# A change to a kernel

A Trainium2 kernel in raw Bass. Each change is traced through the code before it is run; then its result is given, and at the end why.

## The inputs

From the reference program:

~~~python
D_MODEL = 2048
BATCH = 1
SEQ = 256
DEPTH = 1
EPS = 1e-6
CHUNK = 128
A_GROUPS = 8
A_WIDTH = 1024
A_GROUP_DIM = A_WIDTH // A_GROUPS
B_WIDTH = 1024
SHORT_CONV = 3
ATTN_HEADS = 8
ATTN_HEAD_DIM = 128
C_WIDTH = ATTN_HEADS * ATTN_HEAD_DIM
IDX_HEADS = 16
IDX_HEAD_DIM = 64
TOPK_MAX = 256
Q_BLOCK = 128
NUM_BUCKETS = 32
MAX_DISTANCE = 128
NEG_INF = -1e30
SECTION_SIZES = (
    A_WIDTH, A_WIDTH, A_WIDTH,
    B_WIDTH, B_WIDTH, B_WIDTH, B_WIDTH,
    C_WIDTH, C_WIDTH, C_WIDTH, C_WIDTH,
    IDX_HEADS * IDX_HEAD_DIM, IDX_HEAD_DIM, IDX_HEADS,
    D_MODEL, D_MODEL, D_MODEL,
)
IN_COLS = 18512
kernel_name = "hybrid_gated_sgu_shortconv_dsa"
_drawn_inputs = setup_inputs
def setup_inputs(seed: int = 0) -> dict:
    key = jax.random.key(seed)
    ks = jax.random.split(key, 14)
    f32 = jnp.float32
    nrm = lambda k, shape, s: jax.random.normal(k, shape, f32) * s
    return {
        "x": nrm(ks[0], (BATCH, SEQ, D_MODEL), 1.0),
        "norm_g": 1.0 + nrm(ks[1], (DEPTH, D_MODEL), 0.02),
        "w_in": nrm(ks[2], (DEPTH, D_MODEL, IN_COLS), D_MODEL ** -0.5),
        "a_ws": nrm(ks[3], (DEPTH, A_GROUPS, CHUNK, CHUNK), CHUNK ** -0.5),
        "a_b": 1.0 + nrm(ks[4], (DEPTH, A_GROUPS, CHUNK), 0.1),
        "b_conv": nrm(ks[5], (DEPTH, SHORT_CONV, B_WIDTH), SHORT_CONV ** -0.5),
        "p_a": nrm(ks[6], (DEPTH, A_WIDTH, D_MODEL), A_WIDTH ** -0.5),
        "p_b": nrm(ks[7], (DEPTH, B_WIDTH, D_MODEL), B_WIDTH ** -0.5),
        "p_c": nrm(ks[8], (DEPTH, C_WIDTH, D_MODEL), C_WIDTH ** -0.5),
        "w_o": nrm(ks[9], (DEPTH, D_MODEL, D_MODEL), D_MODEL ** -0.5),
        "rel_bias": nrm(ks[10], (NUM_BUCKETS, ATTN_HEADS), 0.5),
        "final_g": 1.0 + nrm(ks[11], (D_MODEL,), 0.02),
    }
def setup_inputs(seed=0):
    import zlib
    import numpy as np
    out = dict(_drawn_inputs(seed))
    spreads = {}
    factors = {'norm_g': 3.01, 'final_g': 8.444, 'a_b': 5.079, 'rel_bias': 4.338}
    for name, (base, spread) in spreads.items():
        noise = np.random.default_rng([zlib.crc32(name.encode()), seed]).standard_normal(out[name].shape)
        drawn = base * np.exp(spread * noise) if base else spread * noise
        out[name] = __import__('jax').numpy.asarray(drawn.astype(out[name].dtype))
    for name, factor in factors.items():
        out[name] = (out[name] * factor).astype(out[name].dtype)
    return out
~~~

## The kernel

This version passes the check below. Parts that the changes do not touch are left out, as marked.

~~~python
from contextlib import ExitStack
import concourse.bass as bass
from concourse import mybir
F32 = mybir.dt.float32
F32R = mybir.dt.float32r
ACT = mybir.ActivationFunctionType
ALU = mybir.AluOpType
AX_X = mybir.AxisListType.X
P = 128
SEQ = 256
D = 2048
T = SEQ // P
KD = D // P
WIDTH = 1024
KW = WIDTH // P
HEADS = 8
IDX_HEADS = 16
IDX_DIM = 64
TOPK = 64
# ... lines 20 to 25 stand in the diff
TAKEN = -3e38
SCALE = float(P) ** -0.5
WARM_UP = 14
PIECES = [(0, 256), (256, 512), (512, 1024), (1024, 1536), (1536, 2048)]
N = 512
RING = 4
KS = 2
# ... lines 33 to 56 left out
CH1, CH2, CH3, CH4, CH5, CH6, CH7, CHP, CHO = 0, 4, 12, 14, 18, 26, 34, 36, 48
Q, K, V, BG, BX, BZ = 0, 2, 4, 6, 8, 10
EARLY = 12
CZ, IQ, BC, AZ, YB, AU, AV, GB, GC, GA = 0, 2, 2, 2, 2, 4, 6, 6, 10, 14
KEEP = 18
# ... lines 62 to 67 stand in the diff
    x_v = x[0].rearrange("(t p) d -> p t d", p=P)
    out_v = out[0].rearrange("(t p) d -> p t d", p=P)
    with ExitStack() as ctx:
        def sb(name, shape, dt=F32):
            return ctx.enter_context(nc.sbuf_tensor(name, shape, dt))
        def sem(name):
            return ctx.enter_context(nc.semaphore(name))
# ... lines 75 to 79 left out
        guard = nc.sbuf_tensor("early", [P, T, EARLY * N], F32)
        early = guard.__enter__()
        guard.__exit__(None, None, None)
        yh = sb("yh", [P, 3 * KW, SEQ], F32R)
        yl = sb("yl", [P, 3 * KW, SEQ], F32R)
        keep = sb("keep", [P, T, KEEP * N])
        ws_t = sb("ws_t", [P, KW, P])
        ident = sb("ident", [P, P])
        flip_s = sb("flip_s", [P, P])
        ik_t = sb("ik_t", [P, SEQ])
        iw = sb("iw", [P, T, IDX_HEADS])
        ab_t = sb("ab_t", [P, KW])
        conv_t = sb("conv_t", [P, TAPS, KW])
        stats = sb("stats", [P, 48])
        psum = ctx.enter_context(nc.psum_tensor("psum", [P, 8, N], F32))
        acc = [psum[:, t] for t in range(T)]
        bank = [psum[:, 2 + i] for i in range(6)]
        acc_p = [[psum[:, T * b + t] for t in range(T)] for b in range(3)]
        bank_m = [psum[:, 6 + i] for i in range(2)]
        def section(buf, slot, n=2):
            return buf[:, :, slot * N:(slot + n) * N]
        def chunk(buf, slot, t):
            return buf[:, t, bass.ds(slot * N, N)]
        def block(buf, slot, i):
# ... lines 104 to 109 stand in the diff
        g_t = early[:, 1, 2 * N:2 * N + KD]
        one = early[:, 1, 3 * N:3 * N + 1]
        one_root = early[:, 1, 3 * N + 1:3 * N + 2]
        ikw_acc = psum[0:IKW, 2, 0:SEQ]
# ... lines 114 to 120 left out
        onehot = early[0:BUCKETS, 0, 2560:2560 + SKEW]
        rel = early[0:BUCKETS, 0, 3072:3072 + HEADS]
        table = early[0:HEADS, 0, 3584:3584 + SKEW]
        iw_n = early[:, 0, 4096:4096 + T * IDX_HEADS]
        iw_s = early[IDX_DIM:IKW, 0, 4608:4608 + SEQ]
        bias = keep[:, 0, 8 * N:12 * N].rearrange("p (h s) -> p h s", h=HEADS)
# ... lines 127 to 143 stand in the diff
        part = section(keep, 1, 1)
        x_o = section(keep, 2, 4)
        fg_all = keep[:, 0, 10 * N:14 * N]
# ... lines 147 to 150 left out
        x_loaded = [sem(f"x_loaded{i}") for i in range(len(PIECES))]
# ... lines 152 to 157 left out
        tile0_done = sem("tile0_done")
        evac = [sem(f"evac{t}") for t in range(T)]
        sq_done, var_done, root_done = sem("sq_done"), sem("var_done"), sem("root_done")
        norm_step = sem("norm_step")
        const_ready, gt_done, gt_ready = sem("const_ready"), sem("gt_done"), sem("gt_ready")
        diag_ready, row_done, ik_ready = sem("diag_ready"), sem("row_done"), sem("ik_ready")
        xt_done, hh_ready, hl_ready = sem("xt_done"), sem("hh_ready"), sem("hl_ready")
        iws_ready, iwt_done, iw_ready = sem("iws_ready"), sem("iwt_done"), sem("iw_ready")
# ... lines 166 to 182 stand in the diff
        xo_ready = [sem(f"xo_ready{t}") for t in range(T)]
        xf_ready, inv_ready, stored = sem("xf_ready"), sem("inv_ready"), sem("stored")
        y_ready = [sem(f"y_ready{n}") for n in ("_vector", "_scalar")]
        half_done, y_stored = sem("half_done"), sem("y_stored")
        rest_ready, last_ready = sem("rest_ready"), sem("last_ready")
        block_ = ctx.enter_context(nc.Block())
        @block_.sync
        def _(sp):
# ... lines 191 to 217 left out
            first = SUB1 + 2 * SUB
            for col, count in PHASE1[1:] + PHASE2 + PHASE3 + PHASE4 + PHASE5 + PHASE6 + PHASE7:
# ... lines 220 to 222 left out
                first += SUB * count
            with sp.Fori(0, 4) as j:
                for b in range(3):
# ... lines 226 to 232 stand in the diff
                for g in range(SUB):
                    load(SUBO + SUB * j + g, (SUB1 + g) % RING, KS * g, w_o_v, N * j)
            sp.wait_ge(merge_ready, 4 * T)
            sp.dma_start(fg_all, final_g.unsqueeze(0).to_broadcast([P, D])).then_inc(fg_loaded, 16)
            for i in range(2):
                half = slice(i * WIDTH, (i + 1) * WIDTH)
                sp.wait_ge(y_ready[i], 2)
                sp.dma_start(out_v[:, 0, half], y_out[:, 0, half]).then_inc(stored, 16)
# ... lines 241 to 246 left out
        def _(pool):
            pool.memset(ident[:], 0.0).then_inc(ident_ready, 1)
            pool.wait_ge(ident_ready, 1)
            pool.affine_select(out=ident[:], in_=ident[:], compare_op=ALU.not_equal, fill=1.0, base=0,
                               pattern=[[-1, P]], channel_multiplier=1).then_inc(ident_ready, 1)
            pool.wait_ge(x_loaded[2], 16)
            pool.dma_start(rel, rel_bias).then_inc(small_loaded, 16)
            pool.dma_start(small[0:KW], a_b[0]).then_inc(small_loaded, 16)
            pool.dma_start(small[KW:KW + TAPS * KW], b_conv[0].rearrange("r (k c) -> (r k) c", c=P)).then_inc(small_loaded, 16)
            pool.dma_start(onehot, buckets).then_inc(small_loaded, 16)
            pool.dma_start(flip_s[:], flip).then_inc(small_loaded, 16)
            pool.dma_start(ws_s.rearrange("p (g s) -> p g s", g=KW), a_ws[0].rearrange("g t s -> t g s")).then_inc(small_loaded, 16)
# ... lines 259 to 281 stand in the diff
                    c = slice(j * N, (j + 1) * N)
                    pool.wait_ge(xo_ready[t], j + 1)
                    pool.tensor_tensor(y_out[:, t, c], x_o[:, t, c], fg_all[:, c], ALU.mult).then_inc(xf_ready, 1)
        @block_.scalar
        def _(act):
            def split(n, slot, turn, width=KS * N):
                act.wait_ge(raw_loaded[slot], 16 * (turn + 1))
# ... lines 289 to 298 left out
            def square(t, i):
                half = slice(i * WIDTH, (i + 1) * WIDTH)
# ... lines 301 to 353 left out
            act.copy(iw[:], bank[5][:, 0:T * IDX_HEADS].rearrange("p (t h) -> p t h", t=T)).then_inc(iw_ready, 1)
            act.wait_ge(table_stored, 16)
            def relus(i):
                act.wait_ge(index_done, i + 1)
                act.wait_ge(score_step, 4 * i + 1)
                for h in range(2):
# ... lines 360 to 372 stand in the diff
                        move(CH2 + c, chunk(early, c, 0))
                    split_ahead(SUB2, c, SUB, g)
            index_chunk(0, False, False)
# ... lines 376 to 385 left out
            with act.Fori(0, 4) as c:
                for g in range(SUB):
                    if g == SUB - 1:
                        move(CH4 + c, chunk(early, BX + c, 0))
                    split_ahead(SUB4, c, SUB, g)
# ... lines 391 to 415 stand in the diff
                        move(CH5 + c, chunk(keep, AZ + c, 0))
                    split_ahead(SUB5, c, SUB, g)
            for c in range(3):
# ... lines 419 to 421 left out
            act.wait_ge(evac[1], CH6)
            act.wait_ge(evac[0], CH6)
            act.activation(section(keep, AZ), section(keep, AZ), ACT.Silu).then_inc(silu_ready, 1)
# ... lines 425 to 435 stand in the diff
            for c in range(3):
                mixing_chunk(c)
            with act.Fori(3, 8) as c:
                mixing_chunk(c)
# ... lines 440 to 456 stand in the diff
            act.wait_ge(evac[0], CHP)
            act.wait_ge(evac[1], CHP)
            def high_merged(j, i):
                act.wait_ge(mt_done, 2 * j + i + 1)
                act.copy(hh[:, bass.ds(4 * j + 2 * i, 2)], bank_m[i].rearrange("p (k t) -> p k t", k=2)).then_inc(mh_ready, 1)
            def outputs(j, first):
                for n in range(3 * SUBP):
                    if n % SUBP == 0:
                        gate = (GC, GA, GB)[n // SUBP]
                        here = keep[:, :, bass.ds((gate + j) * N, N)]
# ... lines 467 to 501 left out
            for i in (2, 3):
                here = y_out[:, 0, i * N:(i + 1) * N]
# ... lines 504 to 514 left out
        def _(dve):
# ... lines 516 to 574 left out
            def scores(i):
                for h in range(2):
                    dve.wait_ge(relu_ready, 2 * i + h + 1)
                    for t, s in enumerate((slice(0, P), slice(P, 384))):
                        if t == 0:
# ... lines 580 to 587 stand in the diff
                        move(0, SUB2 + SUB * c + g, chunk(early, c, 1))
# ... lines 589 to 604 stand in the diff
                    dve.wait_ge(top_step, 2 * n + 1)
                    dve.match_replace(score[:, s], top8[:, t], score[:, s], TAKEN).then_inc(top_step, 1)
# ... lines 607 to 610 left out
            dve.tensor_scalar(mask, score, 0.5 * TAKEN, NEG, ALU.is_gt, ALU.mult).then_inc(mask_ready, 1)
# ... lines 612 to 616 left out
            dve.wait_ge(evac[0], CH5)
            dve.wait_ge(evac[1], CH5)
# ... lines 619 to 625 stand in the diff
                                         bias_m[:, bass.ds(v, 1)].rearrange("p a s -> p (a s)"),
                                         ALU.mult, ALU.add).then_inc(soft_step, 1)
                dve.wait_ge(soft_step, 4 * v + 1)
                dve.reduce_max(tmp2[:, 0:1], logit[:, 0:P], AX_X).then_inc(soft_step, 1)
# ... lines 630 to 714 stand in the diff
                    split_ahead(SUB7, c, SUB, g)
            def low_merged(j, i):
                dve.wait_ge(mh_ready, 2 * j + i + 1)
                here = bass.ds(4 * j + 2 * i, 2)
                dve.tensor_tensor(hl[:, here], bank_m[i].rearrange("p (k t) -> p k t", k=2), hh[:, here].bitcast(F32),
                                  ALU.subtract).then_inc(ml_ready, 1)
            def outputs(j, first):
                for n in range(3 * SUBP):
                    if n in (2, 3) and not first:
                        low_merged(j - 1, n - 2)
                    if n % SUBP == SUBP - 1:
                        b = n // SUBP
                        gate = (GC, GA, GB)[b]
                        dst = merged if b == 0 else part
# ... lines 729 to 743 left out
            def residual(j, t):
                here = x_o[:, t, bass.ds(j * N, N)]
# ... lines 746 to 823 left out
        def _(pe):
# ... lines 825 to 841 left out
            def transpose(dst, src, order=ident):
                return pe.transpose(dst, src, order[:])
# ... lines 844 to 858 left out
            def first_product():
# ... lines 860 to 870 left out
                for j in range(KS):
                    for t in range(T):
                        mm = pe.matmul(acc[t], hl[:, j, t * P:(t + 1) * P], w_h[:, j], start=False, stop=False)
# ... lines 874 to 882 left out
            for k in range(KD):
# ... lines 884 to 889 left out
                mm = pe.matmul(ikw_acc, w_h, hl[:, k], start=False, stop=k == KD - 1)
# ... lines 891 to 898 left out
            for i in range(2):
                for j in range(4):
                    mm = transpose(bank[2 + i][:, j * P:(j + 1) * P], ws_s[:, (4 * i + j) * P:(4 * i + j + 1) * P])
# ... lines 902 to 904 left out
            for t in range(T):
                mm = pe.transpose(bank[5][:, t * IDX_HEADS:(t + 1) * IDX_HEADS], iw_s[:, t * P:(t + 1) * P],
                                  ident[IDX_DIM:IKW, IDX_DIM:IKW])
            mm.then_inc(iwt_done, 1)
            with pe.Fori(1, 4) as c:
                for g in range(SUB):
                    product(SUB1 + SUB * c + g, (SUB1 + g) % RING, g, g == SUB - 1, hh, hl, KS * g, CH1 + c, free=evac)
# ... lines 912 to 938 stand in the diff
                for g in range(SUB):
                    product(SUB3 + SUB * c + g, (SUB1 + g) % RING, g, g == SUB - 1, hh, hl, KS * g, CH3 + c, free=evac)
            with pe.Fori(0, 4) as c:
# ... lines 942 to 987 stand in the diff
                attention_chunk(c)
            def mixing_chunk(c):
                i = first_visit(c)
# ... lines 991 to 1029 stand in the diff
                    for k in range(2):
                        for t in range(T):
                            mm = transpose(bank_m[i][:, (2 * k + t) * P:(2 * k + t + 1) * P],
                                           merged[:, t, (2 * i + k) * P:(2 * i + k + 1) * P])
                    mm.then_inc(mt_done, 1)
# ... lines 1035 to 1062 left out
            for i in range(2):
                cols, dst = slice(i * SEQ, (i + 1) * SEQ), psum[:, i, 0:SEQ]
                for k in range(RING * KS, KD):
                    slot, j = (SUB1 + k // KS) % RING, k % KS
# ... lines 1067 to 1069 left out
                    mm = pe.matmul(dst, hl[:, k, P:], w_h, start=False, stop=k == KD - 1)
                    if i == 1 and k % KS == KS - 1:
                        mm.then_inc(sub_used, 1)
                if i == 0:
# ... lines 1074 to 1082 stand in the diff
    eye = np.eye(P, dtype=np.float32)
    dist = np.maximum(SEQ - 1 - np.arange(SKEW), 0)
    exact = BUCKETS // 2
# ... lines 1086 to 1092 stand in the diff
    from concourse.bass_utils import run_bass_kernel_spmd
    nc = bacc.Bacc("TRN2", target_bir_lowering=False, num_devices=1)
    arrays = {name: np.ascontiguousarray(inputs[name]) for name in _INS}
# ... lines 1096 to 1101 left out
~~~

## The check

Each version is built for the chip and then run in the instruction-level simulator with its race detector on. The run must end, and the outputs must be finite and agree with the reference within bounds. A version can fail by a data race, a semaphore race, a deadlock, NaN or inf, wrong values, a read of memory that it has not written, or a refusal by the build. The simulator fills memory that was never written with NaN and refuses most reads of bytes that still belong to an earlier tile.

## Change 1, to the kernel above

~~~diff
--- before.py
+++ after.py
@@ -20,6 +20,8 @@
 BUCKETS = 32
 MAX_DISTANCE = 128
 TAPS = 3
+TURN = 32
+QUARTERS = P // TURN
 SKEW = 3 * P
 EPS = 1e-6
 NEG = -1e30
@@ -62,6 +64,9 @@
 def trunk(nc, x, norm_g, w_in, a_ws, a_b, b_conv, p_a, p_b, p_c, w_o, rel_bias, final_g,
           flip, buckets, out):
     table_dram = nc.dram_tensor("bias_table", (HEADS, SKEW), F32).ap()
+    iq_away, prob_away = (nc.dram_tensor(f"{n}_away", (P, w), F32).ap() for n, w in (("iq", SEQ), ("prob", 384)))
+    qk_away, cg_away = (nc.dram_tensor(f"{n}_away", (P, 2 * SEQ), F32).ap() for n in ("qk", "cg"))
+    yc_away, ya_away = (nc.dram_tensor(f"{n}_away", (T, P, P), F32).ap().rearrange("t c s -> c t s") for n in ("yc", "ya"))
     rows = lambda w: w.rearrange("(k p) n -> p k n", p=P)
     w_in_v, w_o_v = rows(w_in[0]), rows(w_o[0])
     p_v = [rows(p_c[0]), rows(p_a[0]), rows(p_b[0])]
@@ -104,6 +109,18 @@
             return buf[:, :, bass.ds(slot * N + i * P, P)]
         def blk(ap):
             return ap.rearrange("p (a c) -> p a c", c=P)
+        def blocks(ap):
+            return ap.rearrange("p t (j b) -> p t j b", b=TURN)
+        def turned(ap):
+            return ap.rearrange("p (j b t) -> p t j b", j=QUARTERS, b=TURN)
+        def mirrored(ap):
+            return turned(ap)[:, :, :, ::-1]
+        def by_token(ap):
+            return ap.rearrange("p (c t) -> p t c", c=P)
+        def branch_pair(i):
+            slot, first = ((CZ, 0), (YB, 2 * KW), (AU, KW))[i // 4]
+            k = 2 * (i % 4)
+            return first + k, keep[:, :, slot * N + k * P:slot * N + (k + 2) * P].rearrange("p t (k c) -> p k t c", c=P)
         x_s = section(keep, 4, 4)
         squared = section(keep, 0, 4)
         g_s = early[0:KD, 1, N:N + P]
@@ -127,17 +144,26 @@
         bias_m = keep[:, 0, 12 * N:18 * N].rearrange("p (h s) -> p h s", h=HEADS)
         score = keep[:, 0, 4 * N:4 * N + 384]
         relu = keep[:, 0, 5 * N:5 * N + 768].rearrange("p (h s) -> p h s", h=2)
-        iq_s = keep[:, 1, 4 * N:4 * N + SEQ].rearrange("p (t c) -> p t c", t=T)
-        iq_t = keep[:, 1, 5 * N:5 * N + SEQ]
+        iq_b = keep[:, 1, 4 * N:4 * N + SEQ]
+        iq_x = keep[:, 1, 5 * N:5 * N + SEQ]
+        iq_t = by_token(iq_x)
         mask = keep[:, 1, 6 * N:6 * N + 384]
         top8 = stats[:, 0:16].rearrange("p (b c) -> p b c", b=2)
-        qk_s = keep[:, 1, 12 * N:13 * N].rearrange("p (w t c) -> p w t c", w=2, t=T)
-        qk_t = keep[:, 1, 13 * N:14 * N]
+        qk_b = keep[:, 1, 12 * N:13 * N]
+        qk_x = keep[:, 1, 13 * N:14 * N]
+        qk_t = by_token(qk_x)
         logit = keep[:, 1, 14 * N:14 * N + 384]
         prob = keep[:, 1, 15 * N:15 * N + 384]
-        prob_t = keep[:, 1, 16 * N:16 * N + 384]
+        prob_x = keep[:, 1, 16 * N:16 * N + 384]
+        prob_t = by_token(prob_x)
+        prob_b = keep[:, 1, 17 * N:17 * N + 384]
         nmax, rowsum, rrow = stats[:, 16:18], stats[:, 18:20], stats[:, 20:22]
-        cg_s = early[:, 0, 0:N].rearrange("p (w t c) -> p w t c", w=2, t=T)
+        yc_b = early[:, 0, 10 * N:10 * N + SEQ].rearrange("p (t c) -> p t c", t=T)
+        ya_b = early[:, 0, 10 * N + SEQ:11 * N].rearrange("p (t c) -> p t c", t=T)
+        cg_b = early[:, 0, 11 * N:12 * N]
+        cg_x = early[:, 1, 10 * N:11 * N]
+        cg_t = by_token(cg_x)
+        cx = early[:, 1, 11 * N:11 * N + SEQ]
         conv_y = early[:, 0, N:N + SEQ]
         wsg = early[:, 0, 2 * N:2 * N + P]
         merged = section(keep, 0, 1)
@@ -166,17 +192,21 @@
         small_done, small_ready, ws_masked = sem("small_done"), sem("small_ready"), sem("ws_masked")
         table_done, table_ready, table_stored = sem("table_done"), sem("table_ready"), sem("table_stored")
         bias_loaded, iwn_ready, iwf_done = sem("bias_loaded"), sem("iwn_ready"), sem("iwf_done")
-        iq_ready, iqt_done, iqt_ready = sem("iq_ready"), sem("iqt_done"), sem("iqt_ready")
+        iq_turned, iq_landed = sem("iq_turned"), sem("iq_landed")
         index_done, relu_ready, score_step = sem("index_done"), sem("relu_ready"), sem("score_step")
         score_masked, top_step, mask_ready, bias_masked = sem("score_masked"), sem("top_step"), sem("mask_ready"), sem("bias_masked")
         silu_ready, gate_step = sem("silu_ready"), sem("gate_step")
-        qk_ready, qkt_done, qkt_ready, logit_done = sem("qk_ready"), sem("qkt_done"), sem("qkt_ready"), sem("logit_done")
-        soft_step, prob_ready, probt_done, probt_ready = sem("soft_step"), sem("prob_ready"), sem("probt_done"), sem("probt_ready")
+        qk_turned, qk_landed, logit_done = sem("qk_turned"), sem("qk_landed"), sem("logit_done")
+        soft_step, prob_ready, prob_turned, prob_landed = sem("soft_step"), sem("prob_ready"), sem("prob_turned"), sem("prob_landed")
         pv_done, yc_step = sem("pv_done"), sem("yc_step")
         rrow_ready, norm_prob = sem("rrow_ready"), sem("norm_prob")
-        cg_ready, cgt_done, conv_step = sem("cg_ready"), sem("cgt_done"), sem("conv_step")
+        cg_turned, cg_landed, cx_ready = sem("cg_turned"), sem("cg_landed"), sem("cx_ready")
+        conv_step = sem("conv_step")
+        spilled = sem("spilled")
+        yc_turned, yc_landed = sem("yc_turned"), sem("yc_landed")
+        ya_turned, ya_landed = sem("ya_turned"), sem("ya_landed")
         wsg_ready, mix_done, ya_ready = sem("wsg_ready"), sem("mix_done"), sem("ya_ready")
-        yt_done, yh_ready, yl_ready = sem("yt_done"), sem("yh_ready"), sem("yl_ready")
+        yh_ready, yl_ready = sem("yh_ready"), sem("yl_ready")
         sig_ready, merge_step, merge_ready = sem("sig_ready"), sem("merge_step"), sem("merge_ready")
         mt_done, mh_ready, ml_ready = sem("mt_done"), sem("mh_ready"), sem("ml_ready")
         xo_loaded, fg_loaded, ssq_ready = sem("xo_loaded"), sem("fg_loaded"), sem("ssq_ready")
@@ -226,7 +256,6 @@
                     for g in range(SUBP):
                         n = SUBP * b + g
                         load(SUBP0 + 3 * SUBP * j + n, (SUB1 + n) % RING, KS * g, p_v[b], N * j)
-            sp.wait_ge(yt_done, 8)
             sp.wait_ge(yl_ready, 12)
             sp.dma_start(x_o, x_v).then_inc(xo_loaded, 16)
             with sp.Fori(0, 4) as j:
@@ -259,23 +288,84 @@
             pool.wait_ge(table_ready, 1)
             pool.dma_start(table_dram, table).then_inc(table_stored, 16)
             pool.wait_ge(table_stored, 16)
-            pool.dma_start(bias, bass.AP(table_dram.tensor, 0, [[1, P], [SKEW, HEADS], [1, SEQ]])).then_inc(bias_loaded, 16)
+            for i in range(QUARTERS):
+                pool.dma_start(bias[i * TURN:(i + 1) * TURN],
+                               bass.AP(table_dram.tensor, P - TURN - i * TURN, [[1, TURN], [SKEW, HEADS], [1, SEQ]])).then_inc(bias_loaded, 16)
             pool.wait_ge(small_ready, 4)
             pool.affine_select(out=ws_t[:], in_=ws_t[:], compare_op=ALU.is_ge, fill=0.0, base=0,
                                pattern=[[0, KW], [1, P]], channel_multiplier=-1).then_inc(ws_masked, 1)
+            spills = [0]
+            def exchange(dst, src, away, landed):
+                row = src.shape[1]
+                w = row // QUARTERS
+                pool.dma_start(away, src).then_inc(spilled, 16)
+                spills[0] += 16
+                pool.wait_ge(spilled, spills[0])
+                for j in range(QUARTERS):
+                    pool.dma_start(dst[j * TURN:(j + 1) * TURN].rearrange("a (i c) -> a i c", c=w),
+                                   bass.AP(away.tensor, j * w, [[row, TURN], [TURN * row, QUARTERS], [1, w]])).then_inc(landed, 16)
+            def exchange_block(dst, src, away, landed):
+                for i in range(QUARTERS):
+                    pool.dma_start(bass.AP(away.tensor, i * TURN, [[P, TURN], [TURN * P, T * QUARTERS], [1, TURN]]),
+                                   src[i * TURN:(i + 1) * TURN].rearrange("a t (j b) -> a (t j) b", b=TURN)).then_inc(spilled, 16)
+                spills[0] += 16 * QUARTERS
+                pool.wait_ge(spilled, spills[0])
+                pool.dma_start(dst, away).then_inc(landed, 16)
+            for c in range(KW):
+                pool.wait_ge(iq_turned, c + 1)
+                if c >= 1:
+                    pool.wait_ge(index_done, c)
+                exchange(iq_x, iq_b, iq_away, iq_landed)
             pool.wait_ge(score_step, 1 + 4 * HEADS)
-            for i, c in enumerate((0, SEQ)):
-                pool.affine_select(out=score[:, c:c + P], in_=score[:, c:c + P], compare_op=ALU.is_ge, fill=NEG,
-                                   base=P - 1, pattern=[[-1, P]], channel_multiplier=-1).then_inc(score_masked, 1)
+            pool.wait_ge(ws_masked, 1)
+            def causal(ap, done, count):
+                for i in range(QUARTERS):
+                    here = ap[i * TURN:(i + 1) * TURN]
+                    if count + i >= 1:
+                        pool.wait_ge(done, count + i)
+                    pool.affine_select(out=here, in_=here, compare_op=ALU.is_ge, fill=NEG, base=(i + 1) * TURN - 1,
+                                       pattern=[[-1, P]], channel_multiplier=-1).then_inc(done, 1)
+            for n, c in enumerate((0, SEQ)):
+                causal(score[:, c:c + P], score_masked, QUARTERS * n)
             pool.wait_ge(mask_ready, 1)
             for c in (0, SEQ):
-                pool.affine_select(out=mask[:, c:c + P], in_=mask[:, c:c + P], compare_op=ALU.is_ge, fill=NEG,
-                                   base=P - 1, pattern=[[-1, P]], channel_multiplier=-1).then_inc(bias_masked, 1)
-            pool.wait_ge(bias_masked, 2)
-            pool.wait_ge(bias_loaded, 16)
+                causal(mask[:, c:c + P], bias_masked, QUARTERS * (c // SEQ))
+            pool.wait_ge(bias_masked, 2 * QUARTERS)
+            pool.wait_ge(bias_loaded, 16 * QUARTERS)
             for h in range(HEADS):
                 pool.tensor_tensor(bias_m[:, h, 0:P], bias[:, h, P:SEQ], mask[:, 0:P], ALU.add).then_inc(bias_masked, 1)
                 pool.tensor_tensor(bias_m[:, h, P:], bias[:, h], mask[:, P:], ALU.add).then_inc(bias_masked, 1)
+            def head_exchange(v):
+                pool.wait_ge(qk_turned, 2 * v + 2)
+                if v >= 1:
+                    pool.wait_ge(logit_done, v)
+                exchange(qk_x, qk_b, qk_away, qk_landed)
+            def prob_exchange(v):
+                pool.wait_ge(prob_turned, v + 1)
+                if v >= 1:
+                    pool.wait_ge(pv_done, v)
+                exchange(prob_x, prob_b, prob_away, prob_landed)
+            def yc_exchange(v):
+                pool.wait_ge(yc_turned, v + 1)
+                exchange_block(block(keep, CZ, v), yc_b, yc_away, yc_landed)
+            def gate_exchange(c):
+                pool.wait_ge(cg_turned, 2 * c + 2)
+                if c >= 1:
+                    pool.wait_ge(conv_step, 4 * c)
+                exchange(cg_x, cg_b, cg_away, cg_landed)
+            def ya_exchange(c):
+                pool.wait_ge(ya_turned, c + 1)
+                exchange_block(block(keep, AU, c), ya_b, ya_away, ya_landed)
+            for i in range(HEADS + KW):
+                if i < HEADS:
+                    head_exchange(i)
+                else:
+                    gate_exchange(i - HEADS)
+                    ya_exchange(i - HEADS)
+                if 1 <= i < HEADS + 1:
+                    prob_exchange(i - 1)
+                if 2 <= i < HEADS + 2:
+                    yc_exchange(i - 2)
             pool.wait_ge(fg_loaded, 16)
             for j in range(4):
                 for t in range(T if j < 3 else 1):
@@ -360,13 +450,8 @@
                     act.activation(relu[:, h], bank[1 + h][:, 0:384], ACT.Relu).then_inc(relu_ready, 1)
             def index_chunk(c, before, after):
                 for g in range(SUB):
-                    if g == 0:
-                        act.copy(iq_s, block(keep, IQ, c)).then_inc(iq_ready, 1)
-                    if g == 2:
-                        if before:
-                            relus(c - 1)
-                        act.wait_ge(iqt_done, c + 1)
-                        act.copy(iq_t, bank[0][:, 0:SEQ]).then_inc(iqt_ready, 1)
+                    if g == 2 and before:
+                        relus(c - 1)
                     if g == 6 and after:
                         relus(c)
                     if g == SUB - 1:
@@ -391,25 +476,15 @@
             act.wait_ge(evac[1], CH5)
             act.wait_ge(evac[0], CH5)
             act.activation(section(early, BZ), section(early, BZ), ACT.Silu).then_inc(silu_ready, 1)
-            def heads_in(v):
-                for w, slot in enumerate((Q, K)):
-                    act.copy(qk_s[:, w], block(early, slot, v)).then_inc(qk_ready, 1)
-            def heads_turned(v):
-                act.wait_ge(qkt_done, v + 1)
-                act.copy(qk_t, bank[0]).then_inc(qkt_ready, 1)
             def exponents(v):
                 act.wait_ge(soft_step, 4 * v + 4)
                 if first_visit(v) >= 1:
-                    act.wait_ge(probt_done, v)
+                    act.wait_ge(prob_turned, v)
                 for i, part_ in enumerate((slice(0, P), slice(P, 384))):
                     act.activation(prob[:, part_], logit[:, part_], ACT.Exp, bias=nmax[:, i:i + 1],
                                    accum_out=rowsum[:, i:i + 1]).then_inc(prob_ready, 1)
             def attention_chunk(c):
                 for g in range(SUB):
-                    if g == 0:
-                        heads_in(c)
-                    if g == 2:
-                        heads_turned(c)
                     if g == 4 and first_visit(c) >= 1:
                         exponents(c - 1)
                     if g == SUB - 1:
@@ -425,11 +500,14 @@
             def mixing_chunk(c):
                 for g in range(SUB):
                     if g == 0:
-                        for w, slot in enumerate((BX, BG)):
-                            act.copy(cg_s[:, w], block(early, slot, c)).then_inc(cg_ready, 1)
                         act.copy(wsg, ws_t[:, bass.ds(c, 1)].rearrange("p a t -> p (a t)")).then_inc(wsg_ready, 1)
-                    if g == 4 and first_visit(c) == 0:
-                        exponents(7)
+                    if g == 4:
+                        if first_visit(c) == 0:
+                            exponents(7)
+                        act.wait_ge(cg_landed, 64 * c + 64)
+                        if first_visit(c) >= 1:
+                            act.wait_ge(conv_step, 4 * c)
+                        act.copy(cx.rearrange("p (t c) -> p t c", t=T), cg_t[:, 0:T]).then_inc(cx_ready, 1)
                     if g == SUB - 1:
                         move(CH6 + c, chunk(keep, GC + c, 0))
                     split_ahead(SUB6, c, SUB, g)
@@ -440,17 +518,15 @@
             for c in range(2):
                 for g in range(SUB):
                     n = SUB * c + g
-                    if n % 2:
-                        i = n // 2
-                        act.wait_ge(yt_done, i + 1)
-                        act.copy(yh[:, 2 * i:2 * i + 2], bank[i % 2].rearrange("p (k t) -> p k t", k=2)).then_inc(yh_ready, 1)
-                    if n % 4 == 2:
-                        k = n // 2 - 1
-                        if k == 0:
+                    if 2 <= n < 14:
+                        k, y = branch_pair(n - 2)
+                        if n == 2:
+                            act.wait_ge(yc_landed, 16 * KW)
+                        if n == 6:
                             act.wait_ge(conv_step, 4 * KW)
-                        act.copy(yh[:, 2 * KW + k:2 * KW + k + 2].rearrange("p k (t c) -> p k t c", t=T),
-                                 keep[:, :, YB * N + k * P:YB * N + (k + 2) * P].rearrange("p t (k c) -> p k t c", c=P)
-                                 ).then_inc(yh_ready, 1)
+                        if n == 10:
+                            act.wait_ge(ya_landed, 16 * KW)
+                        act.copy(yh[:, k:k + 2].rearrange("p k (t c) -> p k t c", t=T), y).then_inc(yh_ready, 1)
                     if g == SUB - 1:
                         move(CH7 + c, chunk(keep, GB + c, 0))
                     split_ahead(SUB7, c, SUB, g)
@@ -580,8 +656,13 @@
                             dve.wait_ge(score_step, 4 * i + 2 * h + 1)
                         dve.scalar_tensor_tensor(score[:, s], relu[:, h, s], iw[:, t, bass.ds(2 * i + h, 1)],
                                                  score[:, s], ALU.mult, ALU.add).then_inc(score_step, 1)
+            dve.wait_ge(evac[0], CH2)
             def index_chunk(c, before, after):
                 for g in range(SUB):
+                    if g == 0:
+                        if before:
+                            dve.wait_ge(iq_landed, 64 * c)
+                        dve.transpose(mirrored(iq_b), blocks(block(keep, IQ, c))).then_inc(iq_turned, 1)
                     if g == 4 and before:
                         scores(c - 1)
                     if g == SUB - 1:
@@ -589,16 +670,14 @@
                     split_ahead(SUB2, c, SUB, g)
                     if g == SUB - 1 and after:
                         scores(c)
-            index_chunk(0, False, False)
-            with dve.Fori(1, 7) as c:
-                index_chunk(c, True, False)
-            index_chunk(7, True, True)
+            for c in range(KW):
+                index_chunk(c, c >= 1, c == KW - 1)
             for c in range(2):
                 for g in range(SUB):
                     n = SUB * c + g
                     t, s = n % 2, (slice(0, P), slice(P, 384))[n % 2]
                     if n == 0:
-                        dve.wait_ge(score_masked, 2)
+                        dve.wait_ge(score_masked, 2 * QUARTERS)
                     if n >= 2:
                         dve.wait_ge(top_step, 2 * (n - 1))
                     dve.max(top8[:, t], score[:, s]).then_inc(top_step, 1)
@@ -619,7 +698,7 @@
             dve.tensor_tensor(section(early, BX), section(early, BX), section(keep, BC), ALU.mult).then_inc(gate_step, 1)
             dve.wait_ge(silu_ready, 2)
             dve.tensor_tensor(section(early, BG), section(early, BG), section(early, BZ), ALU.mult).then_inc(gate_step, 1)
-            dve.wait_ge(bias_masked, 2 + 2 * HEADS)
+            dve.wait_ge(bias_masked, 2 * QUARTERS + 2 * HEADS)
             def logits_masked(v):
                 dve.wait_ge(logit_done, v + 1)
                 dve.scalar_tensor_tensor(logit, bank[1][:, 0:384], SCALE,
@@ -630,85 +709,91 @@
                 dve.reduce_max(tmp2[:, 1:2], logit[:, P:], AX_X).then_inc(soft_step, 1)
                 dve.wait_ge(soft_step, 4 * v + 3)
                 dve.tensor_scalar(nmax, tmp2, -1.0, None, ALU.mult).then_inc(soft_step, 1)
-            def normalised(v):
+            def turn_heads(v, i):
+                if i >= 1:
+                    dve.wait_ge(qk_landed, 64 * v)
+                for w, slot in enumerate((Q, K)):
+                    dve.transpose((turned if w else mirrored)(qk_b)[:, T * w:T * w + T], blocks(block(early, slot, v))).then_inc(qk_turned, 1)
+            def normalised(v, i):
                 dve.wait_ge(prob_ready, 2 * v + 2)
                 dve.reciprocal(rrow, rowsum).then_inc(rrow_ready, 1)
                 dve.wait_ge(rrow_ready, v + 1)
                 for t, s in enumerate((slice(0, P), slice(P, 384))):
                     dve.tensor_scalar(prob[:, s], prob[:, s], rrow[:, t:t + 1], None, ALU.mult).then_inc(norm_prob, 1)
-            def probs_turned(v):
-                dve.wait_ge(probt_done, v + 1)
-                dve.tensor_copy(prob_t, bank[2][:, 0:384]).then_inc(probt_ready, 1)
-            def gated(v):
+                dve.wait_ge(norm_prob, 2 * v + 2)
+                if i >= 1:
+                    dve.wait_ge(prob_landed, 64 * v)
+                dve.transpose(mirrored(prob_b), blocks(blk(prob))).then_inc(prob_turned, 1)
+            def gated(v, i):
                 dve.wait_ge(pv_done, v + 1)
                 here = block(keep, CZ, v)
                 dve.tensor_tensor(here, bank[3][:, 0:SEQ].rearrange("p (t s) -> p t s", t=T), here,
                                   ALU.mult).then_inc(yc_step, 1)
+                dve.wait_ge(yc_step, v + 1)
+                if i >= 1:
+                    dve.wait_ge(yc_landed, 16 * v)
+                dve.transpose(yc_b, here).then_inc(yc_turned, 1)
             def attention_step(g, v, i):
-                if g == 2 and 2 <= i < 10:
-                    probs_turned(v - 2)
+                if g == 0 and i < 8:
+                    turn_heads(v, i)
                 if g == 3 and 1 <= i < 9:
                     logits_masked(v - 1)
                 if g == 5 and 1 <= i < 9:
-                    normalised(v - 1)
-                if g == 6 and 3 <= i < 11:
-                    gated(v - 3)
+                    normalised(v - 1, i - 1)
+                if g == 6 and 2 <= i < 10:
+                    gated(v - 2, i - 2)
             def attention_chunk(c):
                 for g in range(SUB):
                     attention_step(g, c, first_visit(c))
                     if g == SUB - 1:
                         move(0, SUB5 + SUB * c + g, chunk(keep, AZ + c, 1))
                     split_ahead(SUB5, c, SUB, g)
-            for c in range(3):
-                attention_chunk(c)
-            with dve.Fori(3, 8) as c:
+            for c in range(HEADS):
                 attention_chunk(c)
             dve.wait_ge(silu_ready, 3)
             dve.tensor_tensor(section(keep, AU), section(keep, AU), section(keep, AZ), ALU.mult).then_inc(gate_step, 1)
             dve.wait_ge(gate_step, 3)
             def mixing_chunk(c):
                 for g in range(SUB):
-                    if first_visit(c) < 3:
-                        attention_step(g, 8 + c, 8 + c)
+                    if g == 0:
+                        for w, slot in enumerate((BX, BG)):
+                            dve.transpose(turned(cg_b)[:, T * w:T * w + T], blocks(block(early, slot, c))).then_inc(cg_turned, 1)
                     if g == 3:
-                        dve.wait_ge(cgt_done, c + 1)
-                        tap = [conv_t[:, r, bass.ds(c, 1)] for r in range(TAPS)]
-                        dve.tensor_scalar(conv_y, bank[0][:, 0:SEQ], tap[2], None, ALU.mult).then_inc(conv_step, 1)
-                        for r in range(1, TAPS):
-                            dve.wait_ge(conv_step, 4 * c + r)
-                            dve.scalar_tensor_tensor(conv_y[:, r:], bank[0][:, 0:SEQ - r], tap[2 - r], conv_y[:, r:],
-                                                     ALU.mult, ALU.add).then_inc(conv_step, 1)
-                        dve.wait_ge(conv_step, 4 * c + 3)
-                        dve.tensor_tensor(block(keep, YB, c), conv_y.rearrange("p (t s) -> p t s", t=T),
-                                          bank[0][:, SEQ:].rearrange("p (t s) -> p t s", t=T), ALU.mult).then_inc(conv_step, 1)
-                    if g == 5:
                         dve.wait_ge(mix_done, c + 1)
                         dve.scalar_tensor_tensor(block(keep, AU, c), bank[4][:, 0:SEQ].rearrange("p (t s) -> p t s", t=T),
                                                  ab_t[:, bass.ds(c, 1)], block(keep, AU, c), ALU.add,
                                                  ALU.mult).then_inc(ya_ready, 1)
+                        dve.wait_ge(ya_ready, c + 1)
+                        if first_visit(c) >= 1:
+                            dve.wait_ge(ya_landed, 16 * c)
+                        dve.transpose(ya_b, block(keep, AU, c)).then_inc(ya_turned, 1)
+                    if first_visit(c) < 2:
+                        attention_step(g, 8 + c, 8 + c)
+                    if g == 6:
+                        dve.wait_ge(cx_ready, c + 1)
+                        tap = [conv_t[:, r, bass.ds(c, 1)] for r in range(TAPS)]
+                        dve.tensor_scalar(conv_y, cx, tap[2], None, ALU.mult).then_inc(conv_step, 1)
+                        for r in range(1, TAPS):
+                            dve.wait_ge(conv_step, 4 * c + r)
+                            dve.scalar_tensor_tensor(conv_y[:, r:], cx[:, 0:SEQ - r], tap[2 - r], conv_y[:, r:],
+                                                     ALU.mult, ALU.add).then_inc(conv_step, 1)
+                        dve.wait_ge(conv_step, 4 * c + 3)
+                        dve.tensor_tensor(block(keep, YB, c), conv_y.rearrange("p (t s) -> p t s", t=T),
+                                          cg_t[:, T:], ALU.mult).then_inc(conv_step, 1)
                     if g == SUB - 1:
                         move(0, SUB6 + SUB * c + g, chunk(keep, GC + c, 1))
                     split_ahead(SUB6, c, SUB, g)
-            for c in range(3):
-                mixing_chunk(c)
-            with dve.Fori(3, 8) as c:
+            for c in range(KW):
                 mixing_chunk(c)
             dve.wait_ge(conv_step, 4 * KW)
             for c in range(2):
                 for g in range(SUB):
                     n = SUB * c + g
-                    done = (n + 1) // 2 + (n + 2) // 4
-                    if n % 2:
-                        i = n // 2
-                        dve.wait_ge(yh_ready, done)
-                        dve.tensor_tensor(yl[:, 2 * i:2 * i + 2], bank[i % 2].rearrange("p (k t) -> p k t", k=2),
-                                          yh[:, 2 * i:2 * i + 2].bitcast(F32), ALU.subtract).then_inc(yl_ready, 1)
-                    if n % 4 == 2:
-                        k = n // 2 - 1
-                        dve.wait_ge(yh_ready, done)
-                        dve.tensor_tensor(yl[:, 2 * KW + k:2 * KW + k + 2].rearrange("p k (t c) -> p k t c", t=T),
-                                          keep[:, :, YB * N + k * P:YB * N + (k + 2) * P].rearrange("p t (k c) -> p k t c", c=P),
-                                          yh[:, 2 * KW + k:2 * KW + k + 2].bitcast(F32).rearrange("p k (t c) -> p k t c", t=T),
+                    if 2 <= n < 14:
+                        k, y = branch_pair(n - 2)
+                        dve.wait_ge(yh_ready, n - 1)
+                        dve.tensor_tensor(yl[:, k:k + 2].rearrange("p k (t c) -> p k t c", t=T), y,
+                                          yh[:, k:k + 2].bitcast(F32).rearrange("p k (t c) -> p k t c", t=T),
                                           ALU.subtract).then_inc(yl_ready, 1)
                     if g == SUB - 1:
                         move(0, SUB7 + n, chunk(keep, GB + c, 1))
@@ -912,27 +997,26 @@
             pe.wait_ge(iwn_ready, T)
             pe.matmul(bank[5][:, 0:T * IDX_HEADS], flip_s[:], iw_n, start=True, stop=True).then_inc(iwf_done, 1)
             pe.wait_ge(ik_ready, 3)
-            def index(i):
-                pe.wait_ge(iqt_ready, i + 1)
+            def index(i, first=False):
+                pe.wait_ge(iq_landed, 64 * i + 64)
+                if not first:
+                    pe.wait_ge(relu_ready, 2 * i)
                 for h in range(2):
                     half = slice(h * IDX_DIM, (h + 1) * IDX_DIM)
-                    pe.matmul(bank[1 + h][:, 0:P], iq_t[half, 0:P], ik_t[half, 0:P], start=True, stop=True)
-                    mm = pe.matmul(bank[1 + h][:, P:384], iq_t[half, P:SEQ], ik_t[half], start=True, stop=True)
+                    q = [iq_t[half, t] for t in range(T)]
+                    pe.matmul(bank[1 + h][:, 0:P], q[0], ik_t[half, 0:P], start=True, stop=True)
+                    mm = pe.matmul(bank[1 + h][:, P:384], q[1], ik_t[half], start=True, stop=True)
                 mm.then_inc(index_done, 1)
-            def index_chunk(c, before, after):
+            def index_chunk(c, before, after, first=False):
                 for g in range(SUB):
                     product(SUB2 + SUB * c + g, (SUB1 + g) % RING, g, g == SUB - 1, hh, hl, KS * g, CH2 + c, free=evac)
-                    if g == 1:
-                        if before:
-                            index(c - 1)
-                        pe.wait_ge(iq_ready, c + 1)
-                        for t in range(T):
-                            mm = transpose(bank[0][:, t * P:(t + 1) * P], iq_s[:, t], flip_s)
-                        mm.then_inc(iqt_done, 1)
+                    if g == 1 and before:
+                        index(c - 1, first)
                     if g == 5 and after:
                         index(c)
             index_chunk(0, False, False)
-            with pe.Fori(1, 7) as c:
+            index_chunk(1, True, False, first=True)
+            with pe.Fori(2, 7) as c:
                 index_chunk(c, True, False)
             index_chunk(7, True, True)
             for c in range(2):
@@ -942,46 +1026,31 @@
                 for g in range(SUB):
                     product(SUB4 + SUB * c + g, (SUB1 + g) % RING, g, g == SUB - 1, hh, hl, KS * g, CH4 + c, free=evac)
             def values(v, i):
-                pe.wait_ge(probt_ready, v + 1)
+                pe.wait_ge(prob_landed, 64 * v + 64)
                 if i >= 1:
                     pe.wait_ge(yc_step, v)
                 vs = [early[:, t, bass.ds(V * N + v * P, P)] for t in range(T)]
-                pe.matmul(bank[3][:, 0:P], prob_t[:, 0:P], vs[0], start=True, stop=True)
-                pe.matmul(bank[3][:, P:SEQ], prob_t[:, P:SEQ], vs[0], start=True, stop=False)
-                pe.matmul(bank[3][:, P:SEQ], prob_t[:, SEQ:384], vs[1], start=False, stop=True).then_inc(pv_done, 1)
+                p = [prob_t[:, i] for i in range(3)]
+                pe.matmul(bank[3][:, 0:P], p[0], vs[0], start=True, stop=True)
+                pe.matmul(bank[3][:, P:SEQ], p[1], vs[0], start=True, stop=False)
+                pe.matmul(bank[3][:, P:SEQ], p[2], vs[1], start=False, stop=True).then_inc(pv_done, 1)
             def logits(v, i):
-                pe.wait_ge(qkt_ready, v + 1)
+                pe.wait_ge(qk_landed, 64 * v + 64)
                 if i >= 1:
                     pe.wait_ge(soft_step, 4 * v - 3)
-                pe.matmul(bank[1][:, 0:P], qk_t[:, 0:P], qk_t[:, SEQ:SEQ + P], start=True, stop=True)
-                pe.matmul(bank[1][:, P:384], qk_t[:, P:SEQ], qk_t[:, SEQ:], start=True, stop=True).then_inc(logit_done, 1)
-            def turn_probs(v):
-                pe.wait_ge(norm_prob, 2 * v + 2)
-                for i in range(3):
-                    mm = transpose(bank[2][:, i * P:(i + 1) * P], prob[:, i * P:(i + 1) * P], flip_s)
-                mm.then_inc(probt_done, 1)
-            def turn_heads(v):
-                pe.wait_ge(qk_ready, 2 * v + 2)
-                for w in range(2):
-                    for t in range(T):
-                        mm = transpose(bank[0][:, (2 * w + t) * P:(2 * w + t + 1) * P], qk_s[:, w, t], ident if w else flip_s)
-                mm.then_inc(qkt_done, 1)
-            def attention_natives(v, i):
-                if 3 <= i < 11:
-                    values(v - 3, i - 3)
+                q = [qk_t[:, t] for t in range(T)]
+                pe.matmul(bank[1][:, 0:P], q[0], qk_t[:, T], start=True, stop=True)
+                pe.matmul(bank[1][:, P:384], q[1], qk_t[:, T:], start=True, stop=True).then_inc(logit_done, 1)
+            def attention(v, i):
+                if 2 <= i < 10:
+                    values(v - 2, i - 2)
                 if 1 <= i < 9:
                     logits(v - 1, i - 1)
-            def attention_turns(v, i):
-                if 2 <= i < 10:
-                    turn_probs(v - 2)
-                if i < 8:
-                    turn_heads(v)
             def attention_chunk(c):
                 for g in range(SUB):
                     product(SUB5 + SUB * c + g, (SUB1 + g) % RING, g, g == SUB - 1, hh, hl, KS * g, CH5 + c, free=evac)
                     if g == 1:
-                        attention_natives(c, first_visit(c))
-                        attention_turns(c, first_visit(c))
+                        attention(c, first_visit(c))
             for c in range(3):
                 attention_chunk(c)
             with pe.Fori(3, 8) as c:
@@ -991,39 +1060,20 @@
                 for g in range(SUB):
                     product(SUB6 + SUB * c + g, (SUB1 + g) % RING, g, g == SUB - 1, hh, hl, KS * g, CH6 + c, free=evac)
                     if g == 1:
-                        if i < 3:
-                            attention_natives(8 + c, 8 + c)
+                        if i < 2:
+                            attention(8 + c, 8 + c)
                         pe.wait_ge(wsg_ready, c + 1)
                         if i >= 1:
                             pe.wait_ge(ya_ready, c)
-                            pe.wait_ge(conv_step, 4 * c)
                         pe.matmul(bank[4][:, 0:SEQ], wsg, block(keep, AV, c), start=True, stop=True).then_inc(mix_done, 1)
-                        if i < 3:
-                            attention_turns(8 + c, 8 + c)
-                        pe.wait_ge(cg_ready, 2 * c + 2)
-                        for w in range(2):
-                            for t in range(T):
-                                mm = transpose(bank[0][:, (2 * w + t) * P:(2 * w + t + 1) * P], cg_s[:, w, t])
-                        mm.then_inc(cgt_done, 1)
             for c in range(3):
                 mixing_chunk(c)
             with pe.Fori(3, 8) as c:
                 mixing_chunk(c)
-            pe.wait_ge(ya_ready, KW)
             for c in range(2):
                 for g in range(SUB):
                     n = SUB * c + g
                     product(SUB7 + n, (SUB1 + g) % RING, g, g == SUB - 1, hh, hl, KS * g, CH7 + c, free=evac)
-                    if n % 2 == 0:
-                        i = n // 2
-                        slot, k = (CZ, AU)[i // 4], 2 * (i % 4)
-                        if i >= 2:
-                            pe.wait_ge(yl_ready, yl_after(i - 2))
-                        for j in range(2):
-                            for t in range(T):
-                                mm = transpose(bank[i % 2][:, (2 * j + t) * P:(2 * j + t + 1) * P],
-                                               keep[:, t, slot * N + (k + j) * P:slot * N + (k + j + 1) * P])
-                        mm.then_inc(yt_done, 1)
             def transpose_merged(j):
                 pe.wait_ge(merge_ready, T * j + T)
                 for i in range(2):
@@ -1074,9 +1124,6 @@
                     mm.then_inc(half_done, 1)
 def first_visit(c):
     return c if isinstance(c, int) else 3
-def yl_after(i):
-    n = 2 * i + 1
-    return (n + 1) // 2 + (n + 2) // 4
 _INS = ['x', 'norm_g', 'w_in', 'a_ws', 'a_b', 'b_conv', 'p_a', 'p_b', 'p_c', 'w_o', 'rel_bias', 'final_g']
 def _constants():
     import numpy as np
@@ -1086,7 +1133,8 @@
     large = exact + (np.log(np.maximum(dist, 1) / exact) / np.log(MAX_DISTANCE / exact) * (BUCKETS - exact)).astype(np.int64)
     bucket = np.where(dist < exact, dist, np.minimum(large, BUCKETS - 1))
     onehot = (np.arange(BUCKETS)[:, None] == bucket[None]).astype(np.float32)
-    return {"flip": np.ascontiguousarray(eye[::-1]), "buckets": onehot}
+    flip = eye.reshape(QUARTERS, TURN, P)[:, ::-1].reshape(P, P)
+    return {"flip": np.ascontiguousarray(flip), "buckets": onehot}
 def kernel(**inputs):
     import numpy as np
     import concourse.bacc as bacc
~~~

### Trace

1. Hunks in order.
   - Constants `TURN = 32`, `QUARTERS = 4`. DRAM scratch `iq_away`, `prob_away`, `qk_away`, `cg_away`, `yc_away`, `ya_away`.
   - Views `blocks`, `turned`, `mirrored`, `by_token`, `branch_pair`.
   - Buffers: `iq_b`/`iq_x`, `qk_b`/`qk_x`, `prob_x`, `prob_b` in keep t=1. `yc_b`, `ya_b`, `cg_b` in early t=0 and `cg_x`, `cx` in early t=1, slots 10 and 11 (old BZ).
   - Semaphores `*_turned`, `*_landed`, `cx_ready`, `spilled` replace the PE-turn ones.
   - SP: the `yt_done` wait goes.
   - Pool: quartered bias load and causal masks, plus all exchanges.
   - ACT: turn copies go, `cx` copy comes, the `yh` split is reordered to n = 2..13.
   - DVE: 32x32 transposes, unrolled loops, `yl` split reordered.
   - PE: the iq, qk, prob, cg and branch transposes to banks 0, 1 and 2 go. Matmuls read strided views.
   - `flip` becomes a flip within each quarter.

2. Is the turn arithmetic right? `mirrored(iq_b)` puts in[32i+b, t, 32j+a] at iq_b[32i+a, 64j + 2(31-b) + t]. `exchange`, with w = 64, sends that to iq_x[32j+a, 64i + 2(31-b) + t]. `by_token` reads token position 32i+31-b, t, on channel 32j+a, which is the quarter flip that the new `flip_s` gives `iw`. With three blocks w is 96, with four it is 128; the same sums hold. K and the gates use `turned`, so they stay in order. `prob` is mirrored back.

3. `exchange_block`: yc_b[32i+a, t, 32j+b] holds token 32i+b, channel 32j+a. It goes to address 32i + 128a + 4096(4t+j) + b, that is away[t, 32j+a, 32i+b]. The read "c t s" gives channel on partitions. Correct.

4. Bias and masks: partition 32i+a is token 32i+31-a, so the table offset is 127-(32i+31-a) = 96-32i+a, matching `P - TURN - i * TURN`. The causal test 32i+31-a-f >= 0 matches `base=(i + 1) * TURN - 1` with the partition counted from the slice. Counts: `score_masked` 8, and `bias_masked` 8 then 24; DVE waits 8 and 8+16. These close.

5. Do the index chunks progress? At c=0 DVE turns; pool spills, waits `spilled` 16, and lands 64. PE in chunk 1 waits 64, then signals `index_done` 1. Chunk 4: DVE waits `iq_landed` 256 from exchange 3, which needs `index_done` 3 from `index(2)` in PE chunk 3. Chunk 7: `index(6)` waits 448 and `relu_ready` 12, then `index(7)` waits 512 and 14; ACT's `relus(6)` needs only `index_done` 7. No cycle. Rewriting `iq_away` waits `index_done` c, which follows `iq_landed` 64c.

6. DVE reads `keep[:, 1]` of IQ, written by its own move, with only `dve.wait_ge(evac[0], CH2)`. Is its write visible? The Trainium skill's VectorE page warns that engine order does not make a read-after-write safe. Blocks 0..3 are slot 2, moved in chunk 2. The products name `free=evac`, so PE starts chunk 3 after that move, and DVE's chunk 3 move follows PE. Blocks 4..7 are likewise covered by chunk 4. The bodies of `product` and `move` are left out; nothing printed contradicts this.

7. Attention. In chunk i, pool does head(i), prob(i-1), yc(i-2).
   - i=0: DVE turns head 0, pool lands 64.
   - i=1: PE `logits(0)`, DVE masks, ACT exponents, DVE `normalised(0)` gives `prob_turned` 1.
   - i=2: PE `values(0)` waits 64, DVE `gated(0)` gives `yc_turned` 1.
   - i=5: head 5 needs `logit_done` 5, from `logits(4)` at g=1.
   - Mixing 0: pool takes gate 0 (`cg_turned` 2 at g=0), ya 0 (g=3), prob 7 (g=5), yc 6 (g=6). PE needs `prob_landed` 448 and `qk_landed` 512, both issued at i=7.
   - Mixing 1: `values(7)` waits 512, from i=8.

   The order is free of cycles. Scratch reuse waits `logit_done`, `pv_done`, `conv_step`, or the DVE wait on `yc_landed`/`ya_landed`.

8. `cg_b` is rewritten at chunk c without its own landed wait. DVE waited `cx_ready` c in the chunk before, and ACT gave that after `cg_landed` 64c. Closed. `prob_b` in slot 17 meets the GA move only at mixing c=7, after `pv_done` 8. Closed.

9. Branch split, aliasing. `early` is entered and exited before `yh` and `yl` are allocated, so they share its bytes: early is 2*12*512*4 = 49152 bytes, `yh` 24*256*4 = 24576 and `yl` the same. Early t=0 is therefore `yh`, and t=1 is `yl`. Block k of `yh` is floats 256k to 256k+255 of early t=0.
   - `conv_y`: 512..767, `yh` block 2.
   - `yc_b`: 5120..5375, block 20.
   - `ya_b`: 5376..5631, block 21.
   - `cg_b`: 5632..6143, blocks 22 and 23.

10. ACT's writes: n=2..5 blocks 0..7, n=6..9 blocks 16..23, n=10..13 blocks 8..15. Waits: n=2 `yc_landed` 128, n=6 `conv_step` 32, n=10 `ya_landed` 128. At n=8, `branch_pair(6)` gives first 16 + k 4 = 20, so `act.copy(yh[:, k:k + 2]...)` overwrites `yc_b` and `ya_b`.
    - `yc_b`: the last spill precedes `yc_landed` 128, waited at n=2. Closed.
    - `cg_b` at n=9: ACT itself waited `cg_landed` 512 in mixing 7. Closed.
    - `ya_b`: its last reader is `ya_exchange(7)`, four spill DMAs `src[i * TURN:(i + 1) * TURN]`. Their completion reaches others only through `spilled`, which pool alone waits, and then `ya_landed` 128.

11. Does another wait order that read before n=8? ACT waits `conv_step` 32 at n=6. DVE had waited only `ya_landed` 112 in mixing 7; it signalled `ya_turned` 8 and went on to the convolution. The convolution depends on `cg_landed` 512, and pool issues gate 7 before ya 7. PE's phase 7 waits nothing from pool. The printed DVE split waits `yh_ready`, and ring traffic runs among SP, ACT, DVE and PE. Only `if n == 10: act.wait_ge(ya_landed, 16 * KW)` gives the order, two steps late. The DMA read of `ya_b` and the ACT write of `yh[:, 21]` are unordered.

12. Related: n=3 writes blocks 2 and 3 over `conv_y`, while `conv_step` 32 is waited at n=6. A ring wait might order this through PE's phase 7 start; `split_ahead` is left out, so it stays possible only. The old code waited `conv_step` at n=2, before writing block 2.

13. Remaining places: `yh_ready` and `yl_ready` reach 12, and DVE waits n-1. SP's `x_o` load waits `yl_ready` 12, which follows every read of slots 2 to 5. Strided fp32 transposes and matmul operands stay within three free dims; the Trainium skill names no rule against them.

14. Weighing: values, counts and progress hold. The certain lack of order is `ya_b` for c=7 against ACT's split at n=8, with `conv_y` as a possible second. Several steps of work separate the two in time, so values would likely be right, but a detector that goes by ordering should report the overlap. The forecast is a data race.

Verdict before the run: it fails with a data race (chance of passing: 24 in 100).

### Result

The version failed with a data race.

~~~text
RaceCondition: Single-core race (core 0)
WRITE(yh) without proper synchronization with prior op READ(early) that updates spilled to 1488, but this WRITE only waited on spilled >= 1472. The prior op is SDMA packets on SWDGE queue 0 (qPoolDynamic) engines 0,1,2,3,4,5,6,7,8,9,10,11,12,13,14,15 (#246 on engine 0).
Prior Instruction I-1536 :  PL DMACopy wait:S[ya_turned]>=8 out=[dt.float32@ya_away_set:[[128, 32], [4096, 8], [1, 32]]] in=[dt.float32@early_set+5376:[[12288, 32], [32, 8], [1, 32]]] queue=qPoolDynamic mode=Copy oob_is_err=True cce_op=AluOpType.bypass single_packet=False ant_dge_precooked=False  update:S[spilled]+=16
Current Instruction I-2392 : ACT TensorCopy out=[dt.float32r@yh_set+5120:[[6144, 128], [1, 512]]] in=[dt.float32@keep_set+1536:[[18432, 128], [128, 2], [9216, 2], [1, 128]]]  update:S[yh_ready]++1
~~~

## Trying a fix

Step 11 found it. `ya_b` is at `early_set+5376`; the prior read, bringing `spilled` to 1488, is the first of `ya_exchange(7)`'s four spills. ACT's write at `yh_set+5120` is n=8, ordered only after 1472. Step 12's late `conv_step` wait is the same slip, also leaving `wsg` in block 4 open.

~~~diff
--- before.py
+++ after.py
@@ -523,7 +523,6 @@
                         if n == 2:
                             act.wait_ge(yc_landed, 16 * KW)
-                        if n == 6:
                             act.wait_ge(conv_step, 4 * KW)
-                        if n == 10:
+                        if n == 8:
                             act.wait_ge(ya_landed, 16 * KW)
                         act.copy(yh[:, k:k + 2].rearrange("p k (t c) -> p k t c", t=T), y).then_inc(yh_ready, 1)
~~~

`ya_landed` 128 follows pool's wait for `spilled` 1536, so all four reads of `ya_b` precede n=8. `conv_step` 32 at n=2 covers `conv_y` and `wsg`. Neither wait depends on ACT's phase 7 copies: DVE's mixing 7 and pool's last exchange supply them, so no cycle appears, and no count changes. The risk left is a second fault after n=8 or wrong values in the turned blocks; the arithmetic in steps 2 to 4 holds. Chance of passing: 82 in 100.

The patched version passed the check.

The run confirms that the patched program has no reported race and meets the reference; it was not run on a chip. The `ya_landed` wait at n=8 cures the fault. Moving `conv_step` to n=2 adds order the failure did not call for: the failing run wrote blocks 2 to 5 unreported, so "leaving `wsg` in block 4 open" is a guess at left-out ring waits. No run tested that move alone.

## Why change 1 failed

The deciding rule comes from the Trainium skill's DMA page: a DMA's full completion increment shows that the transfer has finished, its reads of the source included. In the failing version no chain of waits brought that increment of the last `ya_b` spills to ACT before n=8. Before the change no DMA read these bytes: the AU blocks reached `yh` through PE transposes into PSUM, and ACT waited `yt_done`. A chip has the same unordered read and write, so a late spill could send overwritten bytes to `ya_away`; whether timing ever allows it is not run.

The trace in hindsight. Steps 10 and 11 decided it. One clause of step 5 is false: `relus(6)` does not need only `index_done` 7, since `relus` also has `act.wait_ge(score_step, 4 * i + 1)`, that is 25. DVE's `scores(5)` in chunk 6 gives that count, so the step's finding of no cycle stands.

Step 6 rested on left-out lines for the IQ moves and for `product` and `move`; step 14's "values would likely be right" is a guess that no run shows. Step 12's doubt about `conv_y` has an answer for the checker in the failing run: ACT wrote blocks 2 and 3 at n=3, before n=8, and no race was reported there, so something left out, likely the ring traffic, orders it. The patched version moves that wait to n=2 and so cannot show whether it was needed. The counts of steps 4, 5 and 7 and the layouts of steps 2 and 3 stand in the patched version unchanged.

To carry over. When a change puts DMA staging buffers into bytes that a later buffer shares, work out for each write of the later buffer which staging block it covers, and check that the write is ordered, by a wait of its own or through a chain of waits, after the last use of that block. A wait that guards only the write's own source need not give that order.
